# A change to a kernel

A Trainium2 kernel in raw Bass. Each change is traced through the code before it is run; then its result is given, and at the end why.

## The inputs

From the reference program:

~~~python
D_MODEL = 1024
BATCH = 1
SEQ = 512
DEPTH = 1
GRID_W = 64
CTX_LEN = 256
N_BRANCH = 4
MIX_WIDTH = D_MODEL // N_BRANCH
POOL_WINDOWS = (2, 4, 8, 16)
POOL_GROUPS = len(POOL_WINDOWS)
FNET_GROUPS = 4
HYENA_ORDER = 2
HYENA_BANDS = 16
HYENA_POS_DIM = 1 + 2 * HYENA_BANDS
HYENA_FILTER_HIDDEN = 64
HYENA_DECAY_TARGET = 1e-2
HYENA_FAST_DECAY = 0.3
HYENA_SLOW_DECAY = 1.5
HYENA_DECAY_SHIFT = 0.05
SHORT_CONV = 3
NA_HEAD_DIM = 64
NA_HEADS = MIX_WIDTH // NA_HEAD_DIM
NA_WIN_H = 8
NA_WIN_W = 16
FFN_HIDDEN = 2816
EPS = 1e-6
NEG_INF = -1e30
POOL_OFF = 0
FNET_OFF = POOL_OFF + MIX_WIDTH
HYENA_OFF = FNET_OFF + MIX_WIDTH
NA_OFF = HYENA_OFF + 3 * MIX_WIDTH
GATE_OFF = NA_OFF + 3 * MIX_WIDTH
IN_WIDTH = GATE_OFF + N_BRANCH * D_MODEL
N_MIXERS = 2
N_META = 16
FOX_HEADS = 16
FOX_HEAD_DIM = D_MODEL // FOX_HEADS
FOX_Q_BLOCK = 128
HGRN_EXPAND = 128
HGRN_HEADS = D_MODEL // HGRN_EXPAND
HGRN_DK = HGRN_EXPAND
HGRN_DV = D_MODEL // HGRN_HEADS
HGRN_CHUNK = 64
def setup_inputs(seed=0):
    out = dict(first_inputs(seed))
    for name, value in second_inputs(seed + 1).items():
        if name != "x":
            out[name + "_2"] = value
    return out
def setup_inputs(seed=0):
    import zlib
    import numpy as np
    out = dict(_drawn_inputs(seed))
    spreads = {}
    factors = {'ctx': 3.453,
     'b_mod': 4.329,
     'norm1_g': 8.0,
     'norm2_g': 7.646,
     'pool_scale': 8.0,
     'hyena_conv_b': 8.0,
     'hyena_filt_w1': 5.405,
     'hyena_filt_b1': 8.0,
     'hyena_filt_w2': 5.805,
     'hyena_filt_b2': 8.0,
     'hyena_filt_w3': 5.415,
     'hyena_filt_b3': 8.0,
     'hyena_freq': 8.0,
     'na_rpb': 8.0,
     'ffn_conv_b': 8.0,
     'attn_norm_2': 8.0,
     'ffn_norm_2': 3.906,
     'final_norm_2': 2.888,
     'fox_q_norm_2': 8.0,
     'fox_k_norm_2': 8.0}
    for name, (base, spread) in spreads.items():
        noise = np.random.default_rng([zlib.crc32(name.encode()), seed]).standard_normal(out[name].shape)
        drawn = base * np.exp(spread * noise) if base else spread * noise
        out[name] = jnp.asarray(drawn.astype(out[name].dtype))
    for name, factor in factors.items():
        out[name] = (out[name] * factor).astype(out[name].dtype)
    return out
~~~

## The kernel

This version passes the check below. Parts that the changes do not touch are left out, as marked.

~~~python
import math
import numpy as np
import concourse.bass as bass
from concourse import mybir
from concourse.alu_op_type import AluOpType as ALU
F32 = mybir.dt.float32
F32R = mybir.dt.float32r
ACT = mybir.ActivationFunctionType
AX = mybir.AxisListType
L = 512
NT = 528
ROW = 576
# ... lines 13 to 28 left out
class Tally:
# ... lines 30 to 36 left out
    def name(self, *key):
        self.value[key] = self.n
    def at(self, *key):
        return self.sem, self.value.get(key, 1) if self.counting else self.value[key]
    def last(self):
# ... lines 42 to 49 left out
class InOrder:
# ... lines 51 to 55 left out
    def act(self, o, i, f, key=(), bias=None, scale=1.0, accum=None):
        kw = {} if bias is None else {"bias": bias}
        if accum is not None:
            kw["accum_out"] = accum
        self.after_own()
        self.e.activation(o, i, f, scale=scale, **kw).then_inc(*self.done.to(*key))
    def tt(self, o, a, b, op, key=()):
        self.after_own()
        self.e.tensor_tensor(o, a, b, op).then_inc(*self.done.to(*key))
# ... lines 65 to 70 left out
    def stt(self, o, a, s, b, op0, op1, key=()):
        self.after_own()
        self.e.scalar_tensor_tensor(o, a, s, b, op0, op1).then_inc(*self.done.to(*key))
    def cp(self, o, a, key=()):
        self.after_own()
        self.e.tensor_copy(o, a).then_inc(*self.done.to(*key))
    def rcp(self, o, a, key=()):
        self.after_own()
        self.e.reciprocal(o, a).then_inc(*self.done.to(*key))
    def memset(self, o, v, key=()):
        self.after_own()
        self.e.memset(o, v).then_inc(*self.done.to(*key))
    def add_min(self, o, a, b, least, key=()):
        self.after_own()
        self.e.tensor_tensor_reduce(o, a, b, -1.0, 3.0e38, ALU.add, ALU.min, least).then_inc(*self.done.to(*key))
    def negmax(self, o, a, key=()):
        self.after_own()
        self.e.tensor_reduce(o, a, AX.X, ALU.max, negate=True).then_inc(*self.done.to(*key))
    def scan(self, o, a, b, key=()):
        self.after_own()
        self.e.tensor_tensor_scan(o, a, b, 0.0, ALU.mult, ALU.add).then_inc(*self.done.to(*key))
def build(nc, A, out):
# ... lines 93 to 96 left out
    PS = nc.alloc_psum_tensor("PS", [128, 4096], F32)
    def bank(b, n=512, p0=0, p1=128, off=0):
        return PS[p0:p1, b * 512 + off:b * 512 + off + n]
    pe, dve, acts, pool = (Tally(nc.alloc_semaphore(n)) for n in ("pe_done", "dve_done", "act_done", "pool_done"))
# ... lines 101 to 105 left out
    SM = sbt("SM", [128, 144], F32, 2880)
    CACT = sbt("CACT", [128, 16], F32, 3456)
    RST = sbt("RST", [128, 528], F32, 3520)
    FIX = 5632
    assert NV * 4 <= 960
    WS = sbt("WS", [128, 3, 2048], F32, FIX)
    WH = sbt("WH", [128, 2, 2048], F32R, FIX + 24 * U8)
    WL = sbt("WL", [128, 2, 2048], F32R, FIX + 40 * U8)
    WO = (FIX + 24 * U8, FIX + 40 * U8)
    XO = FIX + 56 * U8
    XHR = sbt("XH", [128, 8, ROW], F32R, XO)
    XLR = sbt("XL", [128, 8, ROW], F32R, XO + 32 * ROW)
    SQR = sbt("SQ", [128, 8, ROW], F32, XO + 32 * ROW)
    XH, XL, SQ = (t[:, :, ROW - NT:ROW] for t in (XHR, XLR, SQR))
    XHT, XLT, SQT = (t[:, :, ROW - L:ROW] for t in (XHR, XLR, SQR))
    ZO = XO + 64 * ROW
    HH = sbt("HH", [128, 22, L], F32R, ZO)
    HL = sbt("HL", [128, 22, L], F32R, ZO + 45056)
    X = sbt("X", [128, 8, L], F32, ZO + 90112)
    TO = ZO + 90112 + 16384
    T = [sbt(f"T{i}", [128, L], F32, TO + 2048 * i) for i in range(3)]
    assert base + TO + 6144 <= nc.sbuf_usable_end
    def zone(name, shape, dt, k):
        return sbt(name, shape, dt, ZO + int(k * U8))
# ... lines 130 to 157 left out
    HV = zone("HV", [128, 6, L], F32, 52)
# ... lines 159 to 189 left out
    NTP = [zone(f"NTP{i}", [128, 768], F32, 52 + 3 * i) for i in range(4)]
    AT = sbt("AT", [128, 4, 8], F32, 2880 + 256)
    NPT = [[zone(f"NPT0{j}", [128, 6, 2, 128], F32R, 24 + 6 * j) for j in range(2)],
# ... lines 193 to 196 left out
    MGH = zone("MGH", [128, 8, L], F32R, 16)
    MGL = zone("MGL", [128, 8, L], F32R, 32)
# ... lines 199 to 232 left out
    DECAYS = nc.dram_tensor("decays", (16, NT), F32, kind="Internal").ap()
# ... lines 234 to 236 left out
    VP = [room(f"VP{i}", [128, 5, 128], F32, 20.625 + 2.5 * i) for i in range(2)]
    SUMS = [room(f"SUMS{i}", [128, L], F32, 25.625 + 2 * i) for i in range(2)]
    E4 = zone("E4", [128, 2, 128], F32, 71.5)
# ... lines 240 to 245 stand in the diff
    SHIFTED = SM[:, 136:138]
    CA = CACT[:, :].rearrange("p (j k) -> p j k", j=2)
    MT = MODT[:, :].rearrange("p (m j) -> p m j", j=2)
    def vec(name, i=0, p0=0, p1=128):
        c = VOFF[name] + i
        return VT[p0:p1, c:c + 1]
# ... lines 252 to 257 left out
    w_in, w_mod, w_br, w_out = (rows(n) for n in ("w_in", "w_mod", "w_branch", "w_out"))
    w_up, w_dn, f_in, f_out = (rows(n) for n in ("ffn_w_up", "ffn_w_down", "fox_w_in", "fox_w_out"))
    u_in, u_out = (rows(n) for n in ("ffn_w_in", "ffn_w_out"))
    def cols(w, c, n, raw=False, k0=0, k1=8):
# ... lines 262 to 267 stand in the diff
    GATE = len(chunks)
    for dd in range(4):
        chunks += [cols(w_in, 2048 + b * 1024 + dd * 256, 256) for b in range(4)]
        chunks.append(cols(w_br, dd * 256, 256))
    OUT1 = len(chunks)
    chunks += [cols(w_out, 256 * i, 256) for i in range(4)]
    UP1 = len(chunks)
    chunks += [pairs(w_up, f) for f in range(22)]
    DN1 = len(chunks)
    chunks += [cols(w_dn, 128 * m, 128, k0=11 * h, k1=11 * h + 11) for m in range(8) for h in range(2)]
    FOXP = len(chunks)
    chunks += [cols(f_in, 256 * i, 256) for i in range(12)] + [cols(f_in, 4096, 16)]
    chunks += [cols(f_in, 256 * i, 256) for i in range(12, 16)]
# ... lines 281 to 287 stand in the diff
    RAW = 8
    ws_in = [nc.alloc_semaphore(f"ws_in{i}") for i in range(3)]
    def slot(j):
        return (j - (j > GATE)) % 3
    arrived, filled = [], [0, 0, 0]
    for j, c in enumerate(chunks):
        if j >= RAW:
# ... lines 295 to 301 stand in the diff
    def weights(j):
        nk, n = chunks[j][1:3]
        return tuple(w[:, place(j), 0:nk * n].rearrange("p (k n) -> p k n", k=nk) for w in (WH, WL))
    freed = {j: ("w", j - 2) for j in range(RAW + 2, NCH)}
    freed[PROJ] = ("w", 1)
    freed[PROJ + 1] = ("w", 3)
# ... lines 308 to 313 stand in the diff
            e.wait_ge(*dve.at("wl", GATE))
        if j in (GATE + 2, GATE + 3):
            e.wait_ge(*dve.at("na_max", 8 * (j - GATE) - 9))
        if j == UP1 + 3:
            e.wait_ge(*pe.at("shifted"))
        if j == OUT2 + 2:
            e.wait_ge(*pe.at("fx_scores", 13, 2))
        if j < RAW + 3:
# ... lines 322 to 327 stand in the diff
    def hi_chunk(a, j):
        if j >= NCH:
            return
        nk, n = chunks[j][1:3]
        a.e.wait_ge(ws_in[slot(j)], arrived[j])
        if j in freed:
            a.e.wait_ge(*pe.at(*freed[j]))
        a.act(WH[:, place(j), 0:nk * n], stage(j), ACT.Copy, key=("wh", j))
    def lo_chunk(v, j):
        if j >= NCH:
            return
        nk, n = chunks[j][1:3]
        w = WH[:, place(j), 0:nk * n].bitcast(F32)
        if j == OUT2 + 1:
            v.e.wait_ge(*pe.at("fx_scores", 15, 2))
        v.e.wait_ge(*acts.at("wh", j))
        v.tt(WL[:, place(j), 0:nk * n], stage(j), w, ALU.subtract, key=("wl", j))
    def hi_half(a, j, h):
        if h == 0:
            a.e.wait_ge(ws_in[slot(j)], arrived[j])
            a.e.wait_ge(*pe.at("gate_half", 2 * (j - GATE) - 1))
# ... lines 349 to 352 left out
    def lo_half(v, j, h):
        s = slice(1024 * h, 1024 * h + 1024)
        v.e.wait_ge(*acts.at("wh", j, h))
# ... lines 356 to 358 left out
    def mod_in_load(e, i):
        e.dma_start(MODW[i][:, :, :], w_mod[:, :, 256 * i:256 * i + 256]).then_inc(landing(f"mod_in{i}"), 16)
    LOADS = {}
    def landing(name):
        if name not in LOADS:
            LOADS[name] = nc.alloc_semaphore(f"ld_{name}")
        return LOADS[name]
    def landed(name, n=1):
        return landing(name), 16 * n
    def terms(w, wl, c, n=128, tok=(0, L), XX=(XHT, XLT), nk=8, k0=0):
        return [(w[:, k, c:c + n], wl[:, k, c:c + n], XX[0][:, k0 + k, tok[0]:tok[1]],
                 XX[1][:, k0 + k, tok[0]:tok[1]]) for k in range(nk)]
    def terms_t(w, wl, tok, XX=(XH, XL)):
        return [(XX[0][:, k, tok[0]:tok[1]], XX[1][:, k, tok[0]:tok[1]], w[:, k, :], wl[:, k, :]) for k in range(8)]
    def prod(e, o, trms, key=None, first=True, last=True):
        n = len(trms)
        for i, (lh, ll, rh, rl) in enumerate(trms):
            e.matmul(o, lh, rh, start=first and i == 0, stop=False)
            e.matmul(o, lh, rl, start=False, stop=False)
            ins = e.matmul(o, ll, rh, start=False, stop=last and i == n - 1)
        if key:
            ins.then_inc(*pe.to(*key))
# ... lines 381 to 385 left out
    def prod_by_rows(e, outs, trms, ready, key, between={}):
        for k in range(8):
            if k in between:
                between[k]()
            e.wait_ge(*ready(k))
            for o, tm in zip(outs, trms):
                lh, ll, rh, rl = tm[k]
                e.matmul(o, lh, rh, start=k == 0, stop=False)
                e.matmul(o, lh, rl, start=False, stop=False)
                ins = e.matmul(o, ll, rh, start=False, stop=k == 7)
        ins.then_inc(*pe.to(*key))
    def sums_pe(e, name, tile, n, start, stop, key, step=512):
        for i, x in enumerate(range(0, n, 128)):
            w = min(128, n - x)
            ins = e.matmul(bank(3, 1, p1=w, off=step * i), tile[:, x:x + w], ONE[:, 0:1], start=start, stop=stop)
        ins.then_inc(*pe.to(*key))
    def spread_pe(e, name, n):
        e.wait_ge(*dve.at(name, "diagonal"))
        w = min(128, n)
        e.matmul(bank(3, n), ONE[0:w, :], RST[0:w, 0:n], start=True, stop=True).then_inc(*pe.to(name, "spread"))
    def seven_pe(e, name, n):
        e.wait_ge(*dve.at(name, "sum", 6))
        sums_pe(e, name, T[2], n, True, False, (name, "sums", 6))
# ... lines 409 to 414 left out
    def square_act(a, name, k, src, n=L, tiles=T, direct=()):
        if k >= 3:
            if k - 2 in direct:
                a.e.wait_ge(*pe.at(name, "direct", k - 2))
            else:
                a.e.wait_ge(*dve.at(name, "sum", k - 2))
        a.act(tiles[2 if k == 0 else k % 2][:, 0:n], src, ACT.Square, key=(name, "square", k))
    def square_dve(v, name, k, n=L, tiles=T):
        if k == 0:
            return
        v.e.wait_ge(*acts.at(name, "square", k))
        v.tt(tiles[2][:, 0:n], tiles[2][:, 0:n], tiles[k % 2][:, 0:n], ALU.add, key=(name, "sum", k))
    def root_table_act(a):
        a.act(AT[:, 0, 7:8], ONE[:, 0:1], ACT.Sqrt)
    def root_act(a, name, n, step=512):
        w, nb = min(128, n), -(-n // 128)
        sums = PS[0:w, 1536:1536 + step * nb].rearrange("p (i c) -> p i c", c=step)[:, :, 0]
        a.e.wait_ge(*pe.at(name, "sums"))
        a.act(ST[0:w, 0:nb], sums, ACT.Sqrt, bias=SM[0:w, EPSC:EPSC + 1], scale=1.0 / D, key=(name, "root"))
    def diagonal_dve(v, name, n, before=None):
        w, nb = min(128, n), -(-n // 128)
        v.e.wait_ge(*acts.at(name, "root"))
        v.rcp(ST[0:w, 0:nb], ST[0:w, 0:nb])
        if before:
            v.e.wait_ge(*pe.at(before, "spread"))
        v.tt(RST[0:w, 0:w * nb].rearrange("p (i q) -> p i q", i=nb), ID[0:w, 0:w].unsqueeze(1).broadcast_to([w, nb, w]),
             ST[0:w, 0:nb].unsqueeze(2).broadcast_to([w, nb, w]), ALU.mult, key=(name, "diagonal"))
# ... lines 442 to 459 left out
    def xk(k):
        return X[:, k, :]
# ... lines 462 to 495 left out
    def filt3_pe(e, n):
        p, kind = divmod(n, 2)
# ... lines 498 to 506 left out
    def spectrum_pe(e, i):
        j, kind = divmod(i, 2)
# ... lines 509 to 521 left out
    def spectrum_act(a, i):
        j, kind = divmod(i, 2)
        a.e.wait_ge(*pe.at("spectrum", i, 0))
        a.act((KR, KI)[kind][:, 2 + j, :], bank(EVEN[i]), ACT.Copy, key=("spectrum", i))
    def spectrum_dve(v, i):
        j, kind = divmod(i, 2)
# ... lines 528 to 535 left out
        e.matmul(bank(0, p1=64), FW1[:, :], FT[:, :], start=True, stop=True).then_inc(*pe.to("filt1"))
# ... lines 537 to 540 left out
        e.matmul(bank(1, p1=64), FW2[:, :], FS1[0:64, :], start=True, stop=True).then_inc(*pe.to("filt2"))
# ... lines 542 to 567 left out
    def filt_dve(v, n):
        p, kind = divmod(n, 2)
# ... lines 570 to 580 left out
        sine_dve(v, bank(0, p1=64), "f_b1", 1)
        e.wait_ge(*pe.at("filt2"))
        e.wait_ge(*acts.at("sine", 1))
        sine_dve(v, bank(1, p1=64), "f_b2", 2)
# ... lines 585 to 653 left out
        for kind, op in ((0, ALU.add), (1, ALU.subtract)):
# ... lines 655 to 671 left out
        a.act(dst, src, ACT.Identity, bias=bias, scale=w1, key=key)
# ... lines 673 to 713 left out
        w, wl = weights(j)
# ... lines 715 to 827 left out
        src = HV if n == 0 else Z1
# ... lines 829 to 881 left out
        a.act(hi, full, ACT.Copy, key=key)
# ... lines 883 to 955 left out
        for hi, lo, full, what in ((Q1H, Q1L, Q1, "q_hi"), (K1H, K1L, K1, "k_hi")):
# ... lines 957 to 1047 left out
        hi, lo = NPT[g % 2]
# ... lines 1049 to 1076 left out
        w, wl = weights(j)
# ... lines 1078 to 1094 left out
        hi, lo = (z[:, 3 * x:3 * x + 3, n % 2, :] for z in NPT[(n // 2) % 2])
        return hi, lo, bank(3 + x, 384).rearrange("p (c q) -> p c q", q=128)
    def na_exp_act(a, n):
        tile, st = NTP[n % 4], AT[:, n % 4, :]
# ... lines 1099 to 1133 left out
    def na_max_dve(v, n):
        e = v.e
        h, i = n // 4, n % 4
        tile, st = NTP[n % 4], AT[:, n % 4, :]
# ... lines 1138 to 1145 left out
    def na_rcp_dve(v, n):
        st = AT[:, n % 4, :]
# ... lines 1148 to 1150 left out
    def na_dve(v):
        e = v.e
        na_rcp_dve(v, 0)
        for n in range(2, 21):
# ... lines 1155 to 1158 left out
            if 3 <= n < 19:
                for x in range(2):
                    hi, lo, src = na_parts(n - 3, x)
# ... lines 1162 to 1201 left out
    def gate_pe(e):
        drained = {n: acts.at("gate_raw", n) if n < 4 else acts.at("gate", n) for n in range(5)}
        for dd in range(4):
# ... lines 1205 to 1234 left out
            for x8 in range(8):
# ... lines 1236 to 1238 left out
                tm = [(w[:, 2 * b4 + x, 128 * m:128 * m + 128], wl[:, 2 * b4 + x, 128 * m:128 * m + 128],
# ... lines 1240 to 1311 left out
    def out1_pe(e):
        for i in range(4):
# ... lines 1314 to 1316 left out
            tm = [terms(w, wl, 128 * m, XX=(MGH, MGL)) for m in range(2)]
# ... lines 1318 to 1400 left out
    def up_pe(e, s, j0, norm, conv):
        for f in range(22):
            j = j0 + f
            w, wl = weights(j)
            e.wait_ge(*dve.at("wl", j))
            tm = [terms(w, wl, 128 * m, tok=(0, L)) for m in range(2)]
            if f == 0 and conv:
                e.wait_ge(*dve.at("out1", 5))
                raw = [terms(w, wl, 128 * m, XX=(GXH, GXL)) for m in range(2)]
                prod_by_rows(e, [up_bank(0), up_bank(1)], raw, lambda k: dve.at(norm, "raw_lo", k), (s, 1),
                             {2: lambda: eighth_pe(e, norm, L), 4: lambda: spread_pe(e, norm, L)})
            elif f == 0:
                prod_by_rows(e, [up_bank(0), up_bank(1)], tm, lambda k: dve.at(norm, "lo", k), (s, 1))
                e.wait_ge(*dve.at(norm, "sum", 7))
                sums_pe(e, norm, T[2], L, True, True, (norm, "sums"), step=1)
            elif f == 1 and conv:
                prod_by_rows(e, [up_bank(2), up_bank(3)], tm, lambda k: dve.at(norm, "lo", k), (s, 3))
            for m in range(2 if f > conv else 0):
                n = 2 * f + m
                if n >= 6 and n % 2 == 0:
                    e.wait_ge(*dve.at(s, "first", (n - 6) // 2))
                elif n >= 6:
                    e.wait_ge(*dve.at(s, "second", (n - 6) // 2))
                prod(e, up_bank(n), tm[m], (s, n))
                if n == 3 and not conv:
                    spread_pe(e, norm, L)
            pe.name("w", j)
    def up_act(a, s, j0, norm, conv):
        e = a.e
        for f in range(22):
            if f == 0 and not conv:
# ... lines 1432 to 1434 left out
                e.wait_ge(*pe.at(norm, "spread"))
                a.act(RST[:, 0:L], bank(3), ACT.Copy, key=(norm, "inverse"))
            elif f == 0:
                e.wait_ge(*pe.at(norm, "spread"))
# ... lines 1439 to 1446 left out
            if f >= 2 and conv:
                e.wait_ge(*dve.at(s, "lo", f - 2))
            if conv:
# ... lines 1450 to 1458 left out
                e.wait_ge(*dve.at(s, "first", f))
            else:
                e.wait_ge(*dve.at(s, "first", f))
# ... lines 1462 to 1466 left out
    def up_dve(v, s, j0, norm, conv):
        e = v.e
        for f in range(22):
            if f == 0 and not conv:
# ... lines 1471 to 1473 left out
                e.wait_ge(*acts.at(norm, "inverse"))
# ... lines 1475 to 1482 left out
            if conv and f == 0:
                e.wait_ge(*pe.at(s, 1))
                e.wait_ge(*acts.at(norm, "inverse"))
# ... lines 1486 to 1493 left out
            elif conv:
                e.wait_ge(*acts.at(s, "conv", f))
                conv3_dve(v, T[0][:, :], b1, vec("fconv_w", f), vec("fconv_w", 44 + f), (s, "second", f))
                e.wait_ge(*acts.at(s, "silu", f))
                v.tt(f1, f1, b0, ALU.mult, key=(s, "first", f))
            else:
                e.wait_ge(*pe.at(s, 2 * f + 1))
                v.tt(f1, b0, RST[:, 0:L], ALU.mult, key=(s, "first", f))
                v.tt(T[0][:, :], b1, RST[:, 0:L], ALU.mult)
                e.wait_ge(*acts.at(s, "silu", f))
                v.tt(f1, f1, T[0][:, :], ALU.mult, key=(s, "second", f))
            e.wait_ge(*acts.at(s, "hi", f))
            v.tt(HL[:, f, :], f1, HH[:, f, :].bitcast(F32), ALU.subtract, key=(s, "lo", f))
            if conv and f == META_AT:
# ... lines 1508 to 1513 stand in the diff
            if k >= 4:
                e.wait_ge(*dve.at(s, "x", k - 4))
            for h in range(2):
                j = j0 + 2 * k + h
                w, wl = weights(j)
                e.wait_ge(*dve.at("wl", j))
                if k == 0:
                    e.wait_ge(*dve.at(up, "lo", 11 * h + 10))
                if seven and k == 7 and h == 1:
                    seven_pe(e, seven, L)
# ... lines 1524 to 1552 stand in the diff
        for k in range(8):
            for h in range(2):
                hi_chunk(a, DN1 + 2 * k + h + 1)
            gained_act(a, "norm3", k)
            if k >= 2:
                a.e.wait_ge(*dve.at("norm3", "sum", k - 1))
            a.act((T[0] if k else T[2])[:, :], xk(k), ACT.Square, key=("normf", "square", k))
            a.act(T[1][:, :] if k else RST[:, 0:L], xk(k), ACT.Square, scale=vec("final_g", k), key=("norm3", "square", k))
# ... lines 1561 to 1585 left out
    def full_norm_dve(v, name, gain, before):
        diagonal_dve(v, name, L, before)
        v.e.wait_ge(*pe.at(name, "spread"))
        v.e.wait_ge(*acts.at(name, "gained", 6))
        v.tt(xk(0), xk(0), bank(3), ALU.mult, key=(name, "full", 0))
# ... lines 1591 to 1594 left out
        v.stt(xk(7), xk(7), vec(gain, 7), bank(3), ALU.mult, ALU.mult, key=(name, "full", 7))
    def roots_sums_pe(e):
        e.wait_ge(*dve.at("norm3", "sum", 7))
# ... lines 1598 to 1600 left out
        ins.then_inc(*pe.to("roots", "sums"))
    def roots_act(a):
        a.e.wait_ge(*pe.at("roots", "sums"))
# ... lines 1604 to 1614 left out
        for c, tile, what in ((4, T[0], "norm3"), (0, RST, "normf")):
            v.tt(tile[:, 0:L].rearrange("p (i q) -> p i q", i=4), ID[:, :].unsqueeze(1).broadcast_to([128, 4, 128]),
                 ST[:, c:c + 4].unsqueeze(2).broadcast_to([128, 4, 128]), ALU.mult, key=(what, "diagonal"))
    def roots_spread_pe(e, what):
        b, tile = (6, T[0]) if what == "norm3" else (5, RST)
        e.wait_ge(*dve.at(what, "diagonal"))
        e.matmul(bank(b), ONE[:, :], tile[:, 0:L], start=True, stop=True).then_inc(*pe.to(what, "spread"))
    def roots_turn_pe(e):
        e.wait_ge(*acts.at("inverse"))
# ... lines 1624 to 1629 left out
    def heads_pe(e, what, m, o2, first, last):
        e.wait_ge(*dve.at(what, "sq_lo", m))
# ... lines 1632 to 1636 left out
        ins.then_inc(*pe.to(what, "heads", m))
# ... lines 1638 to 1659 left out
    def foxp_pe(e):
        for i in range(4):
# ... lines 1662 to 1664 left out
            for x in range(2):
                m = 2 * i + x
                tm = terms(w, wl, 128 * x, tok=(0, L))
# ... lines 1668 to 1737 left out
        w, wl = weights(j)
# ... lines 1739 to 1743 left out
        for i in range(4):
# ... lines 1745 to 1747 left out
            for x in range(2):
# ... lines 1749 to 1753 left out
                else:
                    e.wait_ge(*acts.at("k_root"))
                    fx_rows_pe(e, 0)
                    tm = terms(w, wl, 128 * x, tok=(0, L))
# ... lines 1758 to 1786 left out
    def foxp_act(a):
# ... lines 1788 to 1816 left out
        for i in range(4):
            hi_chunk(a, FOXP + 8 + i + 1)
            for c in range(5):
# ... lines 1820 to 1822 left out
                if n == 0:
                    e.wait_ge(*pe.at("k", "heads", 7))
                    a.act(KQ[:, :], PS[0:16, 512 * 6 + HALF0:512 * 6 + HALF0 + NT], ACT.Sqrt, bias=SM[0:16, EPSC:EPSC + 1],
                          scale=1.0 / 64, key=("k_root",))
# ... lines 1827 to 1829 left out
                a.act(VF[0:rows_, c, 256 * i:256 * i + 256], bank(n % 4, 256, p1=rows_), ACT.Copy,
                      scale=SM[0:rows_, RV + c:RV + c + 1], key=("v", n))
# ... lines 1832 to 1921 left out
    QFROM = [max(0, 128 * t - 16) for t in range(5)]
    KEYS = [min(128, NT - 128 * t) for t in range(5)]
# ... lines 1924 to 2010 left out
    def fx_scores_pe(e, h):
# ... lines 2012 to 2018 left out
        for t in range(5):
            k0, k1, q0, n = 128 * t, 128 * t + KEYS[t], QFROM[t], L - QFROM[t]
# ... lines 2021 to 2107 left out
    def fx_max_dve(v, h):
# ... lines 2109 to 2114 left out
        if h >= 4:
            e.wait_ge(*landed(f"fx_shift{h % 4}", 4 * (h // 4)))
# ... lines 2117 to 2182 left out
    def out2_pe(e):
        for i in range(4):
# ... lines 2185 to 2187 left out
            tm = [terms(w, wl, 128 * m, XX=(QO, KO)) for m in range(2)]
# ... lines 2189 to 2191 left out
            else:
                for m in range(2):
# ... lines 2194 to 2196 left out
                    prod(e, out2_bank(n), tm[m], ("out2", n))
            pe.name("w", j)
    def out2_act(a):
        for i in range(4):
            if i:
                hi_chunk(a, OUT2 + i + 1)
# ... lines 2203 to 2208 stand in the diff
                lo_chunk(v, OUT2 + i + 1)
# ... lines 2210 to 2217 stand in the diff
        mix_pe(e)
        na_pe(e)
        gate_pe(e)
        out1_pe(e)
        up_pe(e, "up1", UP1, "norm2", True)
        down_pe(e, "down1", "up1", DN1)
# ... lines 2224 to 2231 stand in the diff
        front_dve(v)
        proj_dve(v)
        mix_dve(v)
        na_dve(v)
        gate_dve(v)
        out1_dve(v)
        up_dve(v, "up1", UP1, "norm2", True)
        down1_dve(v)
# ... lines 2240 to 2247 stand in the diff
        front_act(a)
        proj_act(a)
        mix_act(a)
        na_act(a)
        gate_act(a)
        out1_act(a)
        up_act(a, "up1", UP1, "norm2", True)
        down1_act(a)
# ... lines 2256 to 2263 stand in the diff
        src = A["w_mod"][512 * h:512 * h + 512, 256 * i:256 * i + 256].rearrange("(k p) n -> p k n", p=128)
        e.dma_start(MSRC[:, h, :, :], src).then_inc(landing(f"mod{h}"), 16)
    def gpsimd(e):
# ... lines 2267 to 2272 left out
        e.dma_start(CTX[:, :, :], A["ctxT"].rearrange("(k p) n -> p k n", p=128)).then_inc(landing("ctx"), 16)
        e.wait_ge(*dve.at("norm1", "lo", 7))
# ... lines 2275 to 2277 left out
        e.dma_start(CLS[:, :, :], A["four_l"].rearrange("(k p) n -> p k n", p=128)).then_inc(landing("four_l"), 16)
        e.dma_start(CC, A["four_c"].rearrange("p (k n) -> p k n", k=8)).then_inc(landing("four_c"), 16)
        e.wait_ge(*dve.at("normc", "lo", 7))
        e.wait_ge(*pe.at("norm1", "spread"))
        e.dma_start(PW[:, :, :], A["pool_wd"]).then_inc(landing("pool_wd"), 16)
        e.dma_start(CNT[:, :, :], A["inv_cnt"]).then_inc(landing("inv_cnt"), 16)
# ... lines 2284 to 2292 left out
        e.dma_start(META[:, :, :], A["metaT"].rearrange("(k p) n -> p k n", p=128)).then_inc(landing("meta"), 16)
# ... lines 2294 to 2298 left out
        e.dma_start(X[:, :, :], xsrc).then_inc(landing("x2"), 16)
        e.wait_ge(*pe.at("down1", 15))
        e.dma_start(E16[:, :, :], A["e16"]).then_inc(landing("e16"), 16)
# ... lines 2302 to 2307 stand in the diff
        load(FT[:, :], A["feats"], "feats")
        load(FW1[:, :], A["filt_w1"], "filt_w1")
        load(VT[:, :], A["vecs"], "vecs")
# ... lines 2311 to 2315 left out
        load(X[:, :, :], xsrc, "x")
# ... lines 2317 to 2338 left out
        for h in range(14):
            if h + 4 < 16:
                fx_decay_load(e, h + 4)
            if h + 4 < 16:
                fx_zero_load(e, h)
            fx_shift_load(e, h + 2)
            if h % 2 and (h + 3) // 2 < 8:
# ... lines 2346 to 2351 stand in the diff
        e.wait_ge(*landed("out", 8))
    programs = (tensor, vector, scalar, gpsimd, sync)
    for program in programs:
        program(Dry())
# ... lines 2356 to 2363 left out
def constants():
# ... lines 2365 to 2390 left out
    tt = np.arange(L)
    inv = np.zeros((128, 2, L))
    for g, win in enumerate((2, 4, 8, 16)):
        lo = np.clip(tt - win // 2, 0, L)
# ... lines 2395 to 2414 left out
def pack(x):
    A = {}
# ... lines 2417 to 2483 left out
~~~

## The check

Each version is built for the chip and then run in the instruction-level simulator with its race detector on. The run must end, and the outputs must be finite and agree with the reference within bounds. A version can fail by a data race, a semaphore race, a deadlock, NaN or inf, wrong values, a read of memory that it has not written, or a refusal by the build. The simulator fills memory that was never written with NaN and refuses most reads of bytes that still belong to an earlier tile. The race detector takes semaphore waits and drains, with what follows from them, as order. Queue order serves between TensorE's matmuls and transposes, except in the row-tile case below; on another engine it does not order a compute instruction's write after an earlier compute instruction's read, whatever the distance. It also counts as data races, when nothing orders them, two engines on one PSUM bank and 32-partition quadrant, reads included; two matmuls from different row tiles of one tiling mode into one bank and quadrant; and two Pool instructions in which different Q7 cores both read or both write the same 16 partitions, the cores being counted from each operand's start partition. A wait on an engine's compute instruction covers its earlier compute instructions. Most reads of SBUF or PSUM bytes last written under another tensor's name are refused, padding included.

## Change 1, to the kernel above

~~~diff
--- before.py
+++ after.py
@@ -240,6 +240,18 @@
     TF = room("TF", [128, L], F32, 29.625)
     QO = zone("QO", [128, 8, L], F32R, 0)
     KO = zone("KO", [128, 8, L], F32R, 16)
+    TSH, TSL = (zone(n, [128, 3, 4, 256], F32R, k) for n, k in (("TSH", 32), ("TSL", 76)))
+    TS = zone("TS", [128, 4, 4, 256], F32, 60)
+    SA = zone("SA", [128, 4, 512], F32, 52)
+    SB = zone("SB", [128, 4, 512], F32, 88)
+    UG = zone("UG", [128, 2, 512], F32, 96)
+    PC = zone("PC", [128, 4, 256], F32, 100)
+    XPARK = nc.dram_tensor("xpark", (128, 8 * L), F32, kind="Internal").ap()
+    HPARK = [nc.dram_tensor(f"hpark{i}", (128, 6 * L), F32, kind="Internal").ap() for i in range(2)]
+    def home(f):
+        return f if f < 16 else f - 11
+    def kept(f):
+        return f + 11 if 5 <= f < 11 else home(f)
     A1, AC, A2, QG, FINV, G12, RV = 0, 8, 16, 32, 40, 48, 56
     EPSC = 143
     ST = SM[:, 128:140]
@@ -262,6 +274,8 @@
         return raw, k1 - k0, n, [(0, w[:, k0:k1, c:c + n])]
     def pairs(w, f):
         return False, 8, 256, [(128 * x, w[:, :, 2816 * x + 128 * f:2816 * x + 128 * f + 128]) for x in range(2)]
+    def blocks(w, f):
+        return False, 8, 256, [(x, w[:, :, 2816 * (1 - x) + 128 * f:2816 * (1 - x) + 128 * f + 128]) for x in range(2)]
     chunks = [cols(w_mod, 256 * i, 256, raw=True) for i in range(8)]
     PROJ = len(chunks)
     chunks += [cols(w_in, 256 * i, 256) for i in range(8)]
@@ -281,7 +295,7 @@
     OUT2 = len(chunks)
     chunks += [cols(f_out, 256 * i, 256) for i in range(4)]
     UP2 = len(chunks)
-    chunks += [pairs(u_in, f) for f in range(22)]
+    chunks += [blocks(u_in, f) for f in range(22)]
     DN2 = len(chunks)
     chunks += [cols(u_out, 128 * m, 128, k0=11 * h, k1=11 * h + 11) for m in range(8) for h in range(2)]
     NCH = len(chunks)
@@ -295,7 +309,7 @@
             filled[slot(j)] += 16 * len(c[3])
         arrived.append(filled[slot(j)])
     def place(j):
-        return (j - RAW + (j > GATE) + (j > GATE + 1)) % 2
+        return (j - RAW + (j > GATE) + (j > GATE + 1) + (j >= DN2)) % 2
     def stage(j):
         nk, n = chunks[j][1:3]
         return WS[:, slot(j), 0:nk * n]
@@ -308,6 +322,7 @@
     freed[GATE + 1] = ("w", GATE)
     freed[GATE + 2] = ("w", GATE + 1)
     freed[GATE + 3] = ("na_values", 7)
+    freed[DN2] = ("up2", 21, 5)
     def load_chunk(e, j):
         raw, nk, n, parts = chunks[j]
         if j == GATE + 1:
@@ -322,6 +337,11 @@
             e.wait_ge(*pe.at("w", j - 4))
         else:
             e.wait_ge(*dve.at("wl", j - 3))
+        if UP2 <= j < DN2:
+            view = stage(j).rearrange("p (x k n) -> p x k n", x=2, k=nk)
+            for x, src in parts:
+                e.dma_start(view[:, x, :, :], src).then_inc(ws_in[slot(j)], 16)
+            return
         view = stage(j).rearrange("p (k n) -> p k n", k=nk)
         for c, src in parts:
             e.dma_start(view[:, :, c:c + src.shape[2]], src).then_inc(ws_in[slot(j)], 16)
@@ -1508,6 +1528,306 @@
                 meta_scale_dve(v)
             if conv and f == META_AT + 1:
                 meta_rest_dve(v)
+    UNIT_OF = {1: (0, 0), 6: (1, 0), 5: (1, 1), 7: (2, 0), 3: (2, 1), 4: (3, 1), 2: (3, 0)}
+    def unit(w, f, b):
+        p1 = place(UP2 + 1)
+        if b == 0:
+            return w[:, p1, 0:512] if f % 2 else w[:, p1, 1536:2048]
+        return (w[:, p1, 512:1536], w[:, 1 - p1, 0:1024], w[:, 1 - p1, 1024:2048])[b - 1]
+    def sums_of(f):
+        return SA if f == 1 else SB
+    def unit_source(f, b):
+        st = stage(UP2 + f)
+        if b == 0:
+            return st[:, 0:512]
+        if b == 3:
+            return st.rearrange("p (x n) -> p x n", x=2)[:, :, 512:1024]
+        return sums_of(f)[:, 2 * b - 2:2 * b, :].rearrange("p x n -> p (x n)")
+    def unit_cells(w, f, b):
+        u = unit(w, f, b)
+        return u.rearrange("p (x n) -> p x n", x=2) if b == 3 else u
+    def hi_unit(a, f, b):
+        if b in (0, 3):
+            a.e.wait_ge(ws_in[slot(UP2 + f)], arrived[UP2 + f])
+        else:
+            a.e.wait_ge(*pool.at("up2_s", f, b))
+        if f == 1:
+            a.e.wait_ge(*pe.at("w", UP2 - 1 if b < 2 else UP2))
+        elif b == 0 and f > 2:
+            a.e.wait_ge(*pe.at("up2", f - 2, 1))
+        elif b:
+            a.e.wait_ge(*pe.at("up2", f - 1, (5, 3, 2)[b - 1]))
+        a.act(unit_cells(WH, f, b), unit_source(f, b), ACT.Copy, key=("up2_wh", f, b))
+    def lo_unit(v, f, b):
+        v.e.wait_ge(*acts.at("up2_wh", f, b))
+        v.tt(unit_cells(WL, f, b), unit_source(f, b), unit_cells(WH, f, b).bitcast(F32), ALU.subtract,
+             key=("up2_wl", f, b))
+        if b == 3:
+            dve.name("wl", UP2 + f)
+    def sums_pool(g, f, b):
+        st = stage(UP2 + f).rearrange("p (a n) -> p a n", a=4)
+        S = sums_of(f)
+        if b == 1:
+            g.e.wait_ge(ws_in[slot(UP2 + f)], arrived[UP2 + f])
+        if f == 2 and b == 1:
+            g.e.wait_ge(*landed("x_out"))
+        if f > 1:
+            g.e.wait_ge(*dve.at("up2_wl", f - 1, b))
+        if b == 1:
+            g.tt(S[:, 1, :], st[:, 2, :], st[:, 3, :], ALU.add)
+            g.tt(S[:, 0, :], S[:, 1, :], st[:, 0, :], ALU.subtract, key=("up2_s", f, 1))
+        else:
+            g.tt(S[:, 2, :], st[:, 2, :], st[:, 0, :], ALU.subtract)
+            g.tt(S[:, 3, :], st[:, 1, :], S[:, 0, :], ALU.subtract, key=("up2_s", f, 2))
+    def rows_of(p):
+        if p in (6, 5, 7):
+            x = (6, 5, 7).index(p)
+            return TSH[:, x, :, :], TSL[:, x, :, :]
+        k0, c = {1: (0, 0), 2: (4, 0), 3: (4, 256), 4: (0, 256)}[p]
+        return XHT[:, k0:k0 + 4, c:c + 256], XLT[:, k0:k0 + 4, c:c + 256]
+    PLACE_OF = {1: (0, 0), 6: (0, 256), 5: (1, 0), 7: (1, 256), 3: (2, 0), 4: (2, 256), 2: (3, 0)}
+    def part_bank(f, p, n=256):
+        b, off = PLACE_OF[p]
+        return bank(((0, 1, 2, 3), (6, 4, 5, 7))[f % 2][b], n, off=off)
+    def part_pe(e, f, p):
+        b, x = UNIT_OF[p]
+        wh, wl = (unit(w, f, b)[:, 512 * x:512 * x + 512] for w in (WH, WL))
+        rh, rl = rows_of(p)
+        tm = [(wh[:, 128 * k:128 * k + 128], wl[:, 128 * k:128 * k + 128], rh[:, k, :], rl[:, k, :]) for k in range(4)]
+        prod(e, part_bank(f, p), tm, ("up2", f, p))
+    def up2_pe(e):
+        w, wl = (t[:, place(UP2), :].rearrange("p (x k n) -> p x k n", x=2, k=8) for t in (WH, WL))
+        e.wait_ge(*dve.at("wl", UP2))
+        tm = [terms(w[:, m], wl[:, m], 0) for m in range(2)]
+        prod_by_rows(e, [bank(1), bank(2)], tm, lambda k: dve.at("norm4", "lo", k), ("up2", 0))
+        e.wait_ge(*dve.at("norm4", "sum", 7))
+        pe.name("w", UP2)
+        sums_pe(e, "norm4", T[2], L, True, True, ("norm4", "sums"), step=1)
+        for f in range(1, 22):
+            e.wait_ge(*dve.at("up2_wl", f, 0))
+            if f > 2:
+                e.wait_ge(*dve.at("up2_c11", f - 2))
+            part_pe(e, f, 1)
+            e.wait_ge(*dve.at("up2_wl", f, 1))
+            if f == 1:
+                e.wait_ge(*dve.at("t_lo", 3))
+            part_pe(e, f, 6)
+            if f == 2:
+                e.wait_ge(*dve.at("up2_times", 0))
+            part_pe(e, f, 5)
+            e.wait_ge(*dve.at("up2_wl", f, 2))
+            part_pe(e, f, 7)
+            if f == 1:
+                spread_pe(e, "norm4", L)
+            part_pe(e, f, 3)
+            e.wait_ge(*dve.at("up2_wl", f, 3))
+            if f == 1:
+                e.wait_ge(*dve.at("t_fourth"))
+            part_pe(e, f, 4)
+            part_pe(e, f, 2)
+            pe.name("w", UP2 + f)
+    def up2_copy(a, f, p):
+        a.e.wait_ge(*pe.at("up2", f, {1: 6, 5: 7}[p]))
+        if p == 1 and f > 2:
+            a.e.wait_ge(*dve.at("up2_c11", f - 2))
+        elif p == 5 and f > 1:
+            a.e.wait_ge(*pool.at("up2_c22", f - 1))
+        elif p == 5:
+            a.e.wait_ge(*landed("x_out"))
+        a.act(first_copy(f) if p == 1 else PC[:, 1, :], part_bank(f, p), ACT.Copy, key=("up2_copy", f, p))
+    def first_copy(f):
+        return T[0][:, 256 * (f % 2):256 * (f % 2) + 256]
+    def up2_tile(f):
+        return T[1 + f % 2][:, :]
+    def up2_silu_act(a, f):
+        a.e.wait_ge(*dve.at("up2_first", f))
+        a.act(up2_tile(f), up2_tile(f), ACT.Silu, key=("up2_silu", f))
+    def up2_hi_act(a, f):
+        a.e.wait_ge(*dve.at("up2_times", f))
+        if f == 16:
+            a.e.wait_ge(*landed("h_out", 2))
+        a.act(HH[:, home(f), :], up2_tile(f), ACT.Copy, key=("up2_hi", f))
+    def up2_act(a):
+        hi_unit(a, 1, 0)
+        hi_unit(a, 1, 1)
+        root_act(a, "norm4", L, step=1)
+        hi_unit(a, 1, 2)
+        a.e.wait_ge(*pe.at("w", UP2))
+        a.e.wait_ge(*dve.at("t_fourth_full"))
+        a.act(XHT[:, 0:4, 256:512], TS[:, 3, :, :], ACT.Copy, key=("t_fourth_hi",))
+        for f in range(1, 22):
+            if f > 1:
+                hi_unit(a, f, 3)
+            if f > 1:
+                up2_silu_act(a, f - 1)
+            else:
+                hi_unit(a, 1, 3)
+            if f < 21:
+                hi_unit(a, f + 1, 0)
+            up2_copy(a, f, 1)
+            if f < 21:
+                hi_unit(a, f + 1, 1)
+            else:
+                hi_chunk(a, DN2)
+            up2_copy(a, f, 5)
+            if f == 1:
+                a.e.wait_ge(*pe.at("norm4", "spread"))
+                a.act(RST[:, 0:L], bank(3), ACT.Copy, key=("norm4", "inverse"))
+                up2_silu_act(a, 0)
+            up2_hi_act(a, f - 1)
+            if f < 21:
+                hi_unit(a, f + 1, 2)
+        up2_silu_act(a, 21)
+        up2_hi_act(a, 21)
+    def up2_combined_dve(v, f):
+        e = v.e
+        e.wait_ge(*pe.at("up2", f, 4))
+        e.wait_ge(*pool.at("up2_t", f))
+        v.tt(UG[:, :, :].rearrange("p x n -> p (x n)")[:, 256:768], part_bank(f, 3, 512),
+             PC[:, 2:4, :].rearrange("p x n -> p (x n)"), ALU.add, key=("up2_cc", f))
+        e.wait_ge(*pool.at("up2_c22", f))
+        v.tt(up2_tile(f), UG[:, 1, :], RST[:, 0:L], ALU.mult, key=("up2_first", f))
+        e.wait_ge(*pe.at("up2", f, 2))
+        v.tt(UG[:, 0, 0:256], part_bank(f, 2), first_copy(f), ALU.add, key=("up2_c11", f))
+    def up2_second_dve(v, f):
+        v.e.wait_ge(*pe.at("up2", f, 6))
+        v.e.wait_ge(*acts.at("up2_copy", f, 1))
+        if f == 1:
+            v.e.wait_ge(*landed("x_out"))
+        v.tt(PC[:, 0, :], part_bank(f, 6), first_copy(f), ALU.add, key=("up2_u2", f))
+    def up2_third_dve(v, f):
+        v.e.wait_ge(*pe.at("up2", f, 7))
+        v.tt(PC[:, 3, :], part_bank(f, 7), PC[:, 0, :], ALU.add, key=("up2_u3", f))
+    def up2_times_dve(v, f):
+        v.e.wait_ge(*acts.at("up2_silu", f))
+        v.tt(up2_tile(f), up2_tile(f), bank(1) if f == 0 else UG[:, 0, :], ALU.mult, key=("up2_times", f))
+    def up2_lo_dve(v, f):
+        v.e.wait_ge(*acts.at("up2_hi", f))
+        v.tt(HL[:, home(f), :], up2_tile(f), HH[:, home(f), :].bitcast(F32), ALU.subtract, key=("up2", "lo", f))
+    def up2_dve(v):
+        e = v.e
+        lo_unit(v, 1, 0)
+        lo_unit(v, 1, 1)
+        diagonal_dve(v, "norm4", L)
+        lo_unit(v, 1, 2)
+        e.wait_ge(*acts.at("t_fourth_hi"))
+        v.tt(XLT[:, 0:4, 256:512], TS[:, 3, :, :], XHT[:, 0:4, 256:512].bitcast(F32), ALU.subtract, key=("t_fourth",))
+        for f in range(1, 22):
+            if f > 1:
+                up2_combined_dve(v, f - 1)
+            lo_unit(v, f, 3)
+            if f < 21:
+                lo_unit(v, f + 1, 0)
+            up2_second_dve(v, f)
+            if f > 1:
+                up2_times_dve(v, f - 1)
+            if f < 21:
+                lo_unit(v, f + 1, 1)
+            else:
+                lo_chunk(v, DN2)
+            up2_third_dve(v, f)
+            if f == 1:
+                e.wait_ge(*acts.at("norm4", "inverse"))
+                v.tt(up2_tile(0), bank(2), RST[:, 0:L], ALU.mult, key=("up2_first", 0))
+                up2_times_dve(v, 0)
+            up2_lo_dve(v, f - 1)
+            if f < 21:
+                lo_unit(v, f + 1, 2)
+        up2_combined_dve(v, 21)
+        up2_times_dve(v, 21)
+        up2_lo_dve(v, 21)
+    def up2_pool(g):
+        e = g.e
+        e.wait_ge(*dve.at("t", 3))
+        sums_pool(g, 1, 1)
+        sums_pool(g, 1, 2)
+        sums_pool(g, 2, 1)
+        sums_pool(g, 2, 2)
+        for f in range(1, 22):
+            e.wait_ge(*acts.at("up2_copy", f, 5))
+            e.wait_ge(*dve.at("up2_u2", f))
+            if f > 1:
+                e.wait_ge(*dve.at("up2_first", f - 1))
+            g.tt(PC[:, 2, :], PC[:, 0, :], PC[:, 1, :], ALU.add, key=("up2_t", f))
+            e.wait_ge(*dve.at("up2_u3", f))
+            g.tt(UG[:, 1, 256:512], PC[:, 3, :], PC[:, 1, :], ALU.add, key=("up2_c22", f))
+            if f + 2 < 22:
+                sums_pool(g, f + 2, 1)
+                sums_pool(g, f + 2, 2)
+    def t_first_dve(v, n):
+        v.tt(TS[:, 1, n, :], SQT[:, n, 256:512], SQT[:, n, 0:256], ALU.subtract)
+    def t_third_dve(v, i):
+        v.stt(TS[:, 2, i, :], X[:, i, 256:512], vec("ffn_g", i), SQT[:, i + 4, 256:512], ALU.mult, ALU.subtract)
+    def t_rest_dve(v, i):
+        v.stt(TS[:, 0, i, :], X[:, i, 0:256], vec("ffn_g", i), TS[:, 2, i, :], ALU.mult, ALU.subtract, key=("t", i))
+        v.stt(TS[:, 3, i, :], X[:, i + 4, 0:256], vec("ffn_g", i + 4), TS[:, 0, i, :], ALU.mult, ALU.subtract)
+    def t_hi_act(a, i):
+        a.e.wait_ge(*dve.at("t", i))
+        a.act(TSH[:, :, i, :], TS[:, 0:3, i, :], ACT.Copy, key=("t_hi", i))
+    def t_lo_dve(v, i):
+        v.e.wait_ge(*acts.at("t_hi", i))
+        v.tt(TSL[:, :, i, :], TS[:, 0:3, i, :], TSH[:, :, i, :].bitcast(F32), ALU.subtract, key=("t_lo", i))
+    def down2_pe(e):
+        for k in range(8):
+            if k >= 4:
+                e.wait_ge(*dve.at("down2", "x", k - 4))
+            for h in range(2):
+                j = DN2 + 2 * k + h
+                w, wl = weights(j)
+                e.wait_ge(*dve.at("wl", j))
+                if k == 7 and h == 1:
+                    seven_pe(e, "norm5", L)
+                tm = [(w[:, i, :], wl[:, i, :], HH[:, kept(11 * h + i), :], HL[:, kept(11 * h + i), :]) for i in range(11)]
+                if k == 0 and h == 0:
+                    e.wait_ge(*dve.at("up2", "lo", 4))
+                    prod(e, bank(0), tm[0:5], last=False)
+                    for i in range(3):
+                        e.wait_ge(*landed(f"h_in{i}", 2))
+                        prod(e, bank(0), tm[5 + 2 * i:7 + 2 * i], ("down2", 0) if i == 2 else None, first=False, last=False)
+                else:
+                    if k == 0:
+                        e.wait_ge(*dve.at("up2", "lo", 21))
+                    prod(e, bank((0, 1, 2, 7)[k % 4]), tm, ("down2", 2 * k + h), first=h == 0, last=h == 1)
+                pe.name("w", j)
+    def down2_act(a):
+        for k in range(8):
+            for h in range(2):
+                hi_chunk(a, DN2 + 2 * k + h + 1)
+            if k == 7:
+                root_table_act(a)
+            a.e.wait_ge(*dve.at("down2", "x", k))
+            square_act(a, "norm5", k, xk(k))
+            if k < 7:
+                a.act(xk(k), xk(k), ACT.Copy, scale=vec("final2_g", k), key=("norm5", "gained", k))
+    def down2_dve(v):
+        for k in range(8):
+            for h in range(2):
+                lo_chunk(v, DN2 + 2 * k + h + 1)
+            v.e.wait_ge(*pe.at("down2", 2 * k + 1))
+            v.tt(SQT[:, k % 2, :], bank((0, 1, 2, 7)[k % 4]), RST[:, 0:L], ALU.mult)
+            if k == 0:
+                v.e.wait_ge(*landed("x_in"))
+            v.tt(xk(k), xk(k), SQT[:, k % 2, :], ALU.add, key=("down2", "x", k))
+            if k < 7:
+                square_dve(v, "norm5", k)
+    def park_load(e, what):
+        if what == "x_out":
+            e.wait_ge(*dve.at("norm4", "sum", 7))
+            e.wait_ge(*dve.at("t_fourth_full"))
+            e.dma_start(XPARK.rearrange("p (k n) -> p k n", k=8), X[:, :, :]).then_inc(landing("x_out"), 16)
+        elif what == "h_out":
+            e.wait_ge(*dve.at("up2", "lo", 10))
+            for x, t in enumerate((HH, HL)):
+                e.dma_start(HPARK[x].rearrange("p (k n) -> p k n", k=6), t[:, 5:11, :].bitcast(F32)).then_inc(landing("h_out"), 16)
+        elif what == "h_in":
+            for i, p in enumerate((6, 5, 7)):
+                e.wait_ge(*pe.at("up2", 21, p))
+                for x, t in enumerate((HH, HL)):
+                    e.dma_start(t[:, 16 + 2 * i:18 + 2 * i, :].bitcast(F32), HPARK[x].rearrange("p (k n) -> p k n", k=6)[:, 2 * i:2 * i + 2, :]).then_inc(
+                        landing(f"h_in{i}"), 16)
+        else:
+            e.wait_ge(*dve.at("up2_times", 21))
+            e.dma_start(X[:, :, :], XPARK.rearrange("p (k n) -> p k n", k=8)).then_inc(landing("x_in"), 16)
     DRING = (7, 0, 1, 2)
     def down_pe(e, s, up, j0, seven=None):
         for k in range(8):
@@ -1524,29 +1844,13 @@
                 prod(e, bank(DRING[k % 4]), terms(w, wl, 0, XX=(HH, HL), nk=11, k0=11 * h), (s, 2 * k + h),
                      first=h == 0, last=h == 1)
                 pe.name("w", j)
-    def down_act(a, s, j0, norm):
-        for k in range(8):
-            for h in range(2):
-                hi_chunk(a, j0 + 2 * k + h + 1)
-            if k == 7:
-                root_table_act(a)
-            a.e.wait_ge(*dve.at(s, "x", k))
-            square_act(a, norm, k, xk(k))
-            if k < 7:
-                a.act(xk(k), xk(k), ACT.Copy, scale=vec("final2_g", k), key=(norm, "gained", k))
-    def down_dve(v, s, j0, norm):
-        for k in range(8):
-            for h in range(2):
-                lo_chunk(v, j0 + 2 * k + h + 1)
-            v.e.wait_ge(*pe.at(s, 2 * k + 1))
-            v.tt(xk(k), xk(k), bank(DRING[k % 4]), ALU.add, key=(s, "x", k))
-            if k < 7:
-                square_dve(v, norm, k)
     def gained_act(a, name, k):
         a.e.wait_ge(*dve.at(name, "gained", k))
         a.act(XHT[:, k, 0:L], SQT[:, k, 0:L], ACT.Copy, key=(name, "hi", k))
-    def gained_dve(v, name, k, gain):
+    def gained_dve(v, name, k, gain, between=None):
         v.ts(SQT[:, k, 0:L], xk(k), gain, None, ALU.mult, key=(name, "gained", k))
+        if between:
+            between(v, k % 4)
         v.e.wait_ge(*acts.at(name, "hi", k))
         v.tt(XLT[:, k, 0:L], SQT[:, k, 0:L], XHT[:, k, 0:L].bitcast(F32), ALU.subtract, key=(name, "lo", k))
     def down1_act(a):
@@ -2203,6 +2507,8 @@
             for n in (2 * i, 2 * i + 1):
                 gained_act(a, "norm4", n)
                 square_act(a, "norm4", n, xk(n))
+                if n >= 4:
+                    t_hi_act(a, n - 4)
     def out2_dve(v):
         for i in range(4):
             if i:
@@ -2210,8 +2516,14 @@
             for n in (2 * i, 2 * i + 1):
                 v.e.wait_ge(*pe.at("out2", max(n, 1)))
                 v.tt(xk(n), xk(n), out2_bank(n), ALU.add, key=("out2", n))
-                gained_dve(v, "norm4", n, vec("ffn_g", n))
+                gained_dve(v, "norm4", n, vec("ffn_g", n), t_first_dve if n < 4 else t_third_dve)
                 square_dve(v, "norm4", n)
+                if n >= 4:
+                    t_rest_dve(v, n - 4)
+                if n >= 5:
+                    t_lo_dve(v, n - 5)
+        dve.name("t_fourth_full")
+        t_lo_dve(v, 3)
     def tensor(e):
         front_pe(e)
         proj_pe(e)
@@ -2224,8 +2536,8 @@
         foxp_pe(e)
         fox_pe(e)
         out2_pe(e)
-        up_pe(e, "up2", UP2, "norm4", False)
-        down_pe(e, "down2", "up2", DN2, "norm5")
+        up2_pe(e)
+        down2_pe(e)
         mean_pe(e, "norm5", L)
     def vector(e):
         v = InOrder(e, dve)
@@ -2240,8 +2552,8 @@
         foxp_dve(v)
         fox_dve(v)
         out2_dve(v)
-        up_dve(v, "up2", UP2, "norm4", False)
-        down_dve(v, "down2", DN2, "norm5")
+        up2_dve(v)
+        down2_dve(v)
         full_norm_dve(v, "norm5", "final2_g", "norm4")
     def scalar(e):
         a = InOrder(e, acts)
@@ -2256,8 +2568,8 @@
         foxp_act(a)
         fox_act(a)
         out2_act(a)
-        up_act(a, "up2", UP2, "norm4", False)
-        down_act(a, "down2", DN2, "norm5")
+        up2_act(a)
+        down2_act(a)
         root_act(a, "norm5", L)
     xsrc = A["xT"].rearrange("(k p) n -> p k n", p=128)
     def mod_load(e, i, h):
@@ -2302,6 +2614,7 @@
         e.dma_start(E2[:, :, :], A["e2"]).then_inc(landing("e2"), 16)
         e.dma_start(E4[:, :, :], A["e4"]).then_inc(landing("e4"), 16)
         fox_pool(g)
+        up2_pool(g)
     def sync(e):
         def load(dst, src, name):
             e.dma_start(dst, src).then_inc(landing(name), 16)
@@ -2346,6 +2659,13 @@
                 fx_pair_load(e, (h + 3) // 2)
         for j in range(OUT2 + 1, NCH):
             load_chunk(e, j)
+            if j == UP2 + 2:
+                park_load(e, "x_out")
+            if j == UP2 + 14:
+                park_load(e, "h_out")
+            if j == DN2 + 2:
+                park_load(e, "h_in")
+                park_load(e, "x_in")
         for k in range(8):
             e.wait_ge(*dve.at("norm5", "full", k))
             e.dma_start(out[128 * k:128 * k + 128, :], X[:, k, :]).then_inc(landing("out"), 16)
~~~

### Trace

1. Hunks in order.
- New zones TSH, TSL, TS, SA, SB, UG, PC; DRAM XPARK, HPARK; `home`, `kept`.
- `blocks` swaps the halves and stages chunks UP2..UP2+21 as (x k n).
- `place` flips from DN2; `freed[DN2]`; a new branch in `load_chunk`.
- New up2 on PE, ACT, DVE and Pool: seven part products per f, banks (0,1,2,3) for even f and (6,4,5,7) for odd f. Also `t_*`, `down2_*` and `park_load`.
- `down_act` and `down_dve` removed; `gained_dve` gains `between`.
- The out2 ACT and DVE programs gain the `t_*` calls; the engine programs are rewired; sync issues four parks.

2. Layout. WS is 3×2048×4 = 24576 bytes and WH starts at `FIX + 24 * U8`; U8's own line is left out, and 1024 fits these offsets. From ZO in KiB: HH 0–44, HL 44–88, X 88–104, 2 KiB per row.
- TSH 32–44 is HH rows 16–21; TSL 76–88 is HL rows 16–21.
- TS 60–76 is HL rows 8–15; SA 52–60 is HL rows 4–7.
- SB, UG and PC cover 88–96, 96–100 and 100–104, all of X.
Nothing extends past 104, so no space is added. The last uses of these bytes in fox are left out.

3. Parking X. Can SB, UG or PC overwrite X early? `x_out` waits `("norm4","sum",7)`, which follows ACT's last square, and `t_fourth_full`. Pool at f=2, `up2_copy(1,5)` and `up2_second_dve(1)` each wait `landed("x_out")`. UG writes follow those through `up2_t`. `x_in` waits `("up2_times",21)`, which comes after DVE's wait on `up2_c22` 21. `down2_dve` waits `x_in` before touching `xk(0)`, now written under X's name. Both directions are ordered.

4. Parking H. `home(16..21)` = 5..10 and `kept(5..10)` = 16..21. `h_out` waits `("up2","lo",10)`, and `up2_hi_act(16)` waits `landed("h_out", 2)` = 32. HL row 5 follows through `up2_hi`. `h_in` i waits part 6, 5 or 7 of f=21, the last reader of TSH/TSL block i (4 KiB, two rows). That part depends on `hi_unit(21,1)` or later, after ACT's `h_out` wait, so HPARK is complete. Both DMA sides are F32 by bitcast, so SP needs no cast. Whether the build accepts a plain F32 write into an F32R matmul operand, the Trainium skill does not say; this stays a side risk.

5. Weight units. p1 = `place(UP2+1)` last held OUT2+3, and 1−p1 holds UP2; f=1 waits `("w",UP2-1)` for b<2 and `("w",UP2)` otherwise. PE order is 1,6,5,7,3,4,2, so the last readers of units 1, 2, 3 are parts 5, 3, 2, matching `(5, 3, 2)[b - 1]`. Unit 0 alternates and waits part 1 of f−2. At f=2 it has no wait of its own, but ACT has already waited `("w",UP2-1)`. DN2 lands on p1, columns 0:1408, read last by parts 1, 6, 5 of f=21; `("up2",21,5)` covers them. The stage slot is released at `lo_unit(f,3)`, after `lo_unit(f,2)`, which follows Pool's last read of it.

6. Values. Stage quarters are A11, A12, A21, A22. S[1]=A21+A22, S[0]=S[1]−A11, S[2]=A21−A11, S[3]=A12−S[0]. TS1=B12−B11, TS2=B12−B22, TS0=B11−TS2, TS3=B21−TS0. PC0=P1+P6, PC3=PC0+P7, PC2=PC0+P5. Then C12=P3+PC2, C21=P4+PC3 with the sign carried in TS3, C22=PC3+P5, C11=P2+P1: the Winograd form of the product. x=1 is the first half, the one passed through Silu, and it receives RST; the other RST factor is applied in `down2_dve`. The algebra agrees with the old up2.

7. Two groups in one bank. Parts 1 and 6 share a bank at offsets 0 and 256. The Trainium skill, "PSUM — Partial Sum Buffer", states that a first matmul clears written-bits and leaves data. Part 1's group is finished before part 6 starts, so its result survives.

8. Readers of the first bank (6 at f=1). ACT `up2_copy(f,1)` waits part 6, so PE is finished there. `up2_second_dve` has `wait_ge(*acts.at("up2_copy", f, 1))` before reading part 6. The two engines are serialised by that line.

9. Readers of the second bank. `PLACE_OF` gives 5:(1,0) and 7:(1,256): bank 4 at f=1, bank 1 at f=2, bank 4 at f=21, all 128 partitions. ACT `up2_copy(f,5)` reads part 5 after `pe.at("up2", f, 7)`. DVE `up2_third_dve` reads part 7 with only `v.e.wait_ge(*pe.at("up2", f, 7))`. Does anything else order them?
- f=1, ACT order: hi(1,3), hi(2,0), copy(1,1), hi(2,1), copy(1,5). DVE order: lo(1,3), lo(2,0), second(1), lo(2,1), third(1). DVE's latest ACT wait is `("up2_wh",2,1)`, the instruction before copy(1,5), so it does not cover the copy.
- In the other direction, copy(1,5) waits part 7 and `x_out`. Part 7 waits `("up2_wl",1,2)`, issued on DVE before third(1). Nothing reaches third(1).
- f=2 and f=10: `up2_times(f-1)` waits `up2_silu` f−1, earlier on ACT still. The copy waits `up2_c22` f−1, which follows third(f−1) only.
- f=21: `lo_chunk(DN2)` waits `("wh",DN2)`, again the instruction just before copy(21,5).
The same skill page states that ScalarE and VectorE on one bank and quadrant collide even when both read and the columns are disjoint, and the check counts this as a data race. The pair is unordered on all 21 trips, first on bank 4.

10. Bank reuse. Part 1 of f waits `up2_c11` f−2, after DVE's wait on `up2_t`, which follows copy(f−2,5). At f=2, `("up2_times",0)` frees banks 1 and 2, and bank 3 too, since DVE waited `("norm4","inverse")` first. The third and fourth banks are read by DVE alone, after parts 4 and 2. `down2_pe` reaches bank 0 after `("wl",DN2)`, which follows `up2_combined_dve(20)`.

11. The T terms. `t_first_dve` and `t_third_dve` read SQT inside `between`, before the XLT write that shares those bytes. The overwrite of `XHT[:, 0:4, 256:512]` waits `("w",UP2)`, and part 4, its only later reader, waits `t_fourth`. `t_lo` 3 gates part 6.

12. Progress. The load of UP2+14 needs `lo_unit(11,3)`; `h_out` then needs trip 11 on DVE, which uses chunk UP2+12, already issued. After DN2+2, the `h_in` and `x_in` waits need only chunks up to DN2. The waits of the removed `down_*` functions reappear in `down2_*`. No cycle was found.

13. Weighing. Values, parks, weight slots and progress close on printed lines. The ACT and DVE reads of one PSUM bank in step 9 lack an ordering edge on every schedule and are met at f=1 on bank 4. A build refusal over the bitcast DMAs would come earlier, but nothing printed establishes it. The forecast is failure by a data race of the PSUM bank-conflict kind.

Verdict before the run: it fails with a data race (chance of passing: 4 in 100).

### Result

The version failed with a data race.

~~~text
PsumBankConflict: PSUM bank conflict (core 0): DVE READ(PS) and the earlier Activation READ(PS) both use PSUM bank 4, partitions 0-31, and nothing orders them: the earlier instruction is Activation instruction #684 and engine DVE is only synchronized with Activation instructions through #683.
Prior Instruction I-15343 : ACT Activation wait:S[act_done]>=683 out=[dt.float32@PC_219_set+256:[[1024, 128], [1, 256]]] in=[dt.float32@PS_set+2048:[[4096, 128], [1, 256]], 0, 1, 0] func=ActivationFunctionType.Copy  update:S[act_done]++1
Current Instruction I-12366 : DVE TensorTensor wait:S[dve_done]>=1064 out=[dt.float32@PC_219_set+768:[[1024, 128], [1, 256]]] in=[dt.float32@PS_set+2304:[[4096, 128], [1, 256]], dt.float32@PC_219_set:[[1024, 128], [1, 256]]] op=AluOpType.add  update:S[dve_done]++1
~~~

## Trying a fix

Step 9 found it: on bank 4 at f=1, Activation #684 is `up2_copy(1,5)`, reading PS+2048, and `up2_third_dve(1)` reads PS+2304. DVE is synchronized only through #683, `("up2_wh",2,1)`. The repair must make `up2_third_dve` wait for `("up2_copy", f, 5)` on every trip.

~~~diff
--- before.py
+++ after.py
@@ -1698,4 +1698,5 @@
     def up2_third_dve(v, f):
         v.e.wait_ge(*pe.at("up2", f, 7))
+        v.e.wait_ge(*acts.at("up2_copy", f, 5))
         v.tt(PC[:, 3, :], part_bank(f, 7), PC[:, 0, :], ALU.add, key=("up2_u3", f))
     def up2_times_dve(v, f):
~~~

The wait orders the two reads of banks 4 and 1 on all 21 trips. The new risk is a cycle: `up2_copy(f,5)` needs part 7, and `x_out` or `up2_c22` f−1, whose DVE inputs precede `up2_third_dve(f)`; the ACT instruction before it is one that DVE already awaits. No cycle arises. No count or space changes. A race in left-out fox lines, hidden until now, is the remaining risk, and a pass is likely. Chance of passing: 86 in 100.

The patched version passed the check.

The pass confirms that the added wait removes the reported conflict and brings no deadlock in the simulator; the patched version was not run on a chip. It cures the fault and gives up only the overlap of the two reads. "The repair must make `up2_third_dve` wait" is too strong: `up2_copy(f, 5)` could instead wait for `("up2_u3", f)`. That form was not run.

## Why change 1 failed

The check's rule decides: two engines on one PSUM bank and quadrant need an order, reads included. In `up_dve`, which up2 used before with `conv` False, VectorE read both `b0` and `b1`, likely the two product banks; two reads by one engine do not fall under that rule.

A chip would be harmed when the reads overlap: the Trainium skill, "PSUM — Partial Sum Buffer", states that colliding readers raise an error and mostly get wrong data.

The trace in hindsight. Step 9 decided it: its bank, its trip and the wait that stops one activation short all held.

Step 11 is false in "part 4, its only later reader": DVE's `t_fourth` subtraction also reads `XHT[:, 0:4, 256:512]`, ordered by its wait on `t_fourth_hi`. Step 1 is false for f=0 in "seven part products per f": `up2_pe` forms that trip with `prod_by_rows` as two plain products in banks 1 and 2, and the seven parts begin at f=1.

Step 4's doubt over the bitcast DMAs is settled for the build: the failing version was built and ran, and the patched version keeps those lines and passes. That pass also agrees with steps 6 and 12 on values and progress, in the simulator alone.

Step 2 inferred U8 = 1024 from offsets, its line being left out, and left the last fox uses of those bytes unchecked.

To carry over. When two of TensorE, ScalarE and VectorE use one PSUM bank and 32-partition quadrant, two reads of disjoint columns included, check that waits order the two accesses, directly or through other instructions. Two readers that wait on the same TensorE count are not ordered by that alone.
